# A change to a kernel

A Trainium2 kernel in raw Bass. Each change is traced through the code before it is run; then its result is given, and at the end why.

## The inputs

From the reference program:

~~~python
D_MODEL = 2048
BATCH = 1
SEQ = 256
DEPTH = 1
CHUNK = 64
EPS = 1e-6
RW_HEADS = 16
RW_HEAD_DIM = 64
RW_WIDTH = RW_HEADS * RW_HEAD_DIM
RW_DECAY_RANK = 64
RW_ICL_RANK = 64
RW_GATE_RANK = 160
RW_GN_EPS = 64e-5
RW_SPLITS = (RW_WIDTH, RW_WIDTH, RW_WIDTH, RW_DECAY_RANK, RW_ICL_RANK, RW_GATE_RANK)
RW_IN = 3 * RW_WIDTH + RW_DECAY_RANK + RW_ICL_RANK + RW_GATE_RANK
SA_HEADS = 16
SA_HEAD_DIM = 64
SA_WIDTH = SA_HEADS * SA_HEAD_DIM
SA_SCALE = SA_HEAD_DIM ** -0.5
KV_RANK = 256
IDX_HEADS = 8
IDX_DIM = 64
IDX_SCALE = (IDX_HEADS * IDX_DIM) ** -0.5
TOPK_MAX = 256
Q_BLOCK = 128
REL_BUCKETS = 32
REL_MAX_DIST = 1024
N_BRANCHES = 2
IN_SPLITS = (RW_IN, SA_WIDTH, KV_RANK, IDX_HEADS * IDX_DIM, IDX_DIM, IDX_HEADS, N_BRANCHES * D_MODEL)
IN_TOTAL = RW_IN + SA_WIDTH + KV_RANK + IDX_HEADS * IDX_DIM + IDX_DIM + IDX_HEADS + N_BRANCHES * D_MODEL
PEER_HEADS = 8
PEER_KEYS = 128
PEER_EXPERTS = PEER_KEYS * PEER_KEYS
PEER_QDIM = 256
PEER_HALF = PEER_QDIM // 2
def setup_inputs(seed=0):
    out = dict(first_inputs(seed))
    for name, value in second_inputs(seed + 1).items():
        if name != "x":
            out[name + "_2"] = value
    return out
def setup_inputs(seed=0):
    import zlib
    import numpy as np
    out = dict(_drawn_inputs(seed))
    spreads = {}
    factors = {'ln_x_w': 2.918,
     'kv_norm_g': 3.665,
     'a_out_norm_w_2': 4.53,
     'kv_norm_w_2': 4.888,
     'kv_f_bias_2': 2.699,
     'k_norm_w_2': 8.0,
     'b_norm_w_2': 4.749,
     'b_q_norm_w_2': 8.0,
     'b_out_norm_w_2': 6.084}
    for name, (base, spread) in spreads.items():
        noise = np.random.default_rng([zlib.crc32(name.encode()), seed]).standard_normal(out[name].shape)
        drawn = base * np.exp(spread * noise) if base else spread * noise
        out[name] = __import__('jax').numpy.asarray(drawn.astype(out[name].dtype))
    for name, factor in factors.items():
        out[name] = (out[name] * factor).astype(out[name].dtype)
    return out
~~~

## The kernel

This version passes the check below. Parts that the changes do not touch are left out, as marked.

~~~python
import math
import numpy as np
P = 128
T = 256
NT = T // P
D = 2048
KC = D // P
UNIT = 2048
SLOTS = 4
EPS = 1e-6
NEG = -1e30
TAKEN = -2e30
# ... lines 13 to 30 left out
PK = 128
# ... lines 32 to 38 left out
GROUP = {}
# ... lines 40 to 89 left out
def build(nc, dram, consts):
# ... lines 91 to 97 left out
    X = mybir.AxisListType.X
    ds = bass.ds
    sems = {}
    def S(name):
        if name not in sems:
            sems[name] = nc.alloc_semaphore(name)
        return sems[name]
    def older():
        kept = ("landed", "hi", "lo", "unit_used", "psum_free", "prev_in", "gate_out", "mb_out", "L_in", "T_out", "T_in", "X0_in")
        return [n for n in sems if not n.startswith(kept)]
    def retire(names):
        for n in names:
            nc.release_semaphore(sems.pop(n))
    nc.alloc_sbuf_tensor("arena", (P, (nc.sbuf_usable_end - 16512 - 64) // 4), F32)
    top = nc.sbuf_usable_end
    bump = [16512]
    names = [0]
    def sb(name, shape, dt=F32):
        n = int(np.prod(shape[1:])) * 4
        h = nc.alloc_sbuf_tensor_at(name, tuple(shape), dt, offset=bump[0])
        bump[0] += (n + 31) // 32 * 32
        assert bump[0] <= top, (name, bump[0], top)
        return h
    def over(name, shape, dt, offset):
        return nc.alloc_sbuf_tensor_at(name, tuple(shape), dt, offset=offset)
    PS = nc.alloc_psum_tensor("PS", (P, 8, 512), F32)
    lo_w = [over(f"lo_w{i}", (P, UNIT), F32R, bump[0] + i * UNIT * 4) for i in range(SLOTS)]
    ring = [sb(f"ring{i}", (P, UNIT)) for i in range(SLOTS)]
    hi_base = (top - SLOTS * UNIT * 4) // 32 * 32
    hi_w = [over(f"hi_w{i}", (P, UNIT), F32R, hi_base + i * UNIT * 4) for i in range(SLOTS)]
    x_at = bump[0]
    x = sb("x", (P, NT, D))
# ... lines 130 to 135 stand in the diff
    incl3 = sb("incl3", (P, 3, P))
    chunk = sb("chunk", (P, NCH))
    gcol = sb("gcol", (P, KC))
    rstat = sb("rstat", (P, 8))
    gcol2 = sb("gcol2", (P, KC))
    base = bump[0]
    def scratch(name, shape):
        return nc.dram_tensor(name, shape, F32).ap()
    def bcast(name, n=None, off=0):
        a = dram[name]
        n = n or int(np.prod(a.shape))
        return bass.AP(a.tensor, off, [[0, P], [1, n]])
    def cload(eng, dst, name, sem, rows=P):
        return eng.dma_start(dst, consts[name][0:rows]).then_inc(sem, 16)
    wst = dram["wstream"]
    def stream(sp, name):
        g0, n = GROUP[name], dict(STREAM)[name]
        n = min(n, GROUPS - 1 - g0)
        if n <= 0:
            return
        with sp.Fori(g0, g0 + n) as g:
            for s in range(SLOTS):
                sp.wait_ge(S("unit_used"), g * SLOTS + s + 1)
# ... lines 159 to 162 left out
    def split_hi(a, g, s):
        a.wait_ge(S(f"landed{s}"), g * 16 + 16)
        a.copy(hi_w[s][:, 0:HALF], ring[s][:, 0:HALF]).then_inc(S(f"hi{s}"), 1)
        a.copy(hi_w[s][:, HALF:UNIT], ring[s][:, HALF:UNIT]).then_inc(S(f"hi{s}"), 1)
    def split_lo(v, g, s):
        v.wait_ge(S(f"hi{s}"), g * 2 + 1)
        v.tensor_tensor(lo_w[s][:, 0:HALF], ring[s][:, 0:HALF], hi_w[s][:, 0:HALF].bitcast(F32), ALU.subtract)
        v.wait_ge(S(f"hi{s}"), g * 2 + 2)
        v.tensor_tensor(lo_w[s][:, HALF:UNIT], ring[s][:, HALF:UNIT], hi_w[s][:, HALF:UNIT].bitcast(F32), ALU.subtract)\
            .then_inc(S(f"lo{s}"), 1)
    def dense(t, name, n, kc, a_T, at=0):
        g0 = GROUP[name] + (at if kc == 16 else at // 2)
        n0 = chunks[0]
        def one(j, c, free):
# ... lines 177 to 179 left out
            for q in range(kc // 4):
# ... lines 181 to 183 left out
                for tt in range(NT):
                    for k in range(4):
                        kk = q * 4 + k
                        for p, (xa, wa) in enumerate(((0, hi_w), (0, lo_w), (1, hi_w))):
# ... lines 188 to 190 left out
                mm.then_inc(S("unit_used"), 1)
# ... lines 192 to 203 left out
    def evac(eng, split, name, n, kc, tiles, f, at=0, first=True, last=True,
# ... lines 205 to 213 left out
        def one(j, c, more=True):
# ... lines 215 to 218 left out
            if tiles:
                eng.wait_ge(S("unit_used"), j * (2 * per) + (u0 + per * (c + 1)))
# ... lines 221 to 246 left out
    def to(dst, off=0):
# ... lines 248 to 256 left out
    zs_at = bump[0]
    zs = sb("zs", (P, NT, 288))
    oT = sb("oT", (P, 8, T))
    keep = bump[0]
# ... lines 261 to 263 left out
    early, late, A1 = base, base + 3 * NT * HC * 4, bump[0]
# ... lines 265 to 367 left out
        hf, i = divmod(n, 2)
# ... lines 369 to 376 left out
    with nc.Block() as block:
        @block.sync
        def _(sp):
# ... lines 380 to 454 left out
            for u in range(LASTU):
                sp.wait_ge(S("unit_used"), u + 1)
# ... lines 457 to 501 left out
        def _(t):
            def quarter(u, g):
                slot, tt = u % SLOTS, g // 2
                if u < WIN:
                    m, q = divmod(u, SLOTS)
                    xo, kc = 0, KC
# ... lines 508 to 510 left out
                else:
                    m, q = WIN // SLOTS + 8, u - OUT
                    xo, kc = 0, KC
# ... lines 514 to 527 left out
                for k in range(2 * (g % 2), 2 * (g % 2) + 2):
                    kk_ = q * 4 + k
                    for p, (xa, wa) in enumerate(((hi_x, hi_w), (hi_x, lo_w), (lo_x, hi_w))):
# ... lines 531 to 533 left out
                if g == 3:
                    mm.then_inc(S("unit_used"), 1)
# ... lines 536 to 861 left out
        def _(a):
# ... lines 863 to 865 left out
            def arrive(m, dst, name):
                n = WIDTH.get(m, 512)
                a.wait_ge(S("unit_used"), 4 * m + 4)
# ... lines 869 to 873 left out
            def gate(m):
                c = m - 11
                a.wait_ge(S("unit_used"), 4 * m + 4)
# ... lines 877 to 941 left out
            def turned_y(n):
                hf, i = divmod(n, 2)
                a.wait_ge(S("ya_ps"), n + 1)
                a.copy(hi_x[:, 8 + 4 * hf:12 + 4 * hf, tile(i)], four((6, 7, 4, 7)[n])).then_inc(S("ya_hi"), 1)
            def turned_mixed(c):
                if c >= 2:
                    a.wait_ge(S("unit_used"), WIN + 13 + c)
                for tt in range(NT):
                    a.wait_ge(S("xm_turn"), 2 * c + tt + 1)
                    a.copy(hi_x[:, 4 * c:4 * c + 4, tile(tt)], four(3 + 2 * (c % 2) + tt)).then_inc(S("xm_hi"), 1)
            def first_chunk(c):
                for tt in range(NT):
                    a.wait_ge(S("x_T"), 2 * c + tt + 1)
                    a.copy(hi_x[:, 4 * c:4 * c + 4, tile(tt)], xT[:, 4 * c:4 * c + 4, tile(tt)]).then_inc(S("x_hi"), 1)
# ... lines 956 to 969 left out
            for U in range(1, LASTU + 1):
# ... lines 971 to 1048 left out
                if u in (73, 74):
                    if u == 73:
                        a.wait_ge(S("unit_used"), 74)
                        a.wait_ge(S("o_T"), 2)
                    k = slice(4 * (u - 73), 4 * (u - 73) + 4)
                    a.copy(hi_x[:, k], oT[:, k]).then_inc(S("o_hi"), 1)
# ... lines 1055 to 1157 left out
        def _(v):
# ... lines 1159 to 1173 left out
            def scores(tt):
# ... lines 1175 to 1178 left out
                for h in range(1, 8):
                    v.drain()
                    v.scalar_tensor_tensor(out=score[:, 0:w], in0=relu[:, h, 0:w], scalar=iwr[:, tt, h:h + 1],
                                           in1=score[:, 0:w], op0=ALU.mult, op1=ALU.add)
# ... lines 1183 to 1193 left out
            def penalty(tt):
# ... lines 1195 to 1197 left out
                v.tensor_scalar(pen[:, tt, 0:w], pen[:, tt, 0:w], NEG, None, ALU.add)
                v.drain()
            def maxima(p):
# ... lines 1201 to 1204 left out
                v.tensor_tensor(prob[:, :, 0:w], PS[:, 3:5, 0:w], bias[:, p % 4, :, 0:w], ALU.add)
                v.drain().then_inc(S("qk_read"), 1)
                v.tensor_tensor(prob[:, :, 0:w], prob[:, :, 0:w], pen[:, tt, 0:w].unsqueeze(1).broadcast_to((P, 2, w)), ALU.add)
                v.drain()
                v.tensor_reduce(dst_[:, 0, :], prob[:, :, 0:w], X, ALU.max)
# ... lines 1210 to 1220 left out
            def shift(m, k):
# ... lines 1222 to 1234 left out
                else:
                    v.drain()
                    v.tensor_tensor(src[:, :, 0:n], src[:, :, 0:n], pv_, ALU.add)
                    v.drain().then_inc(S("mixed"), 1)
            tt_ = v.tensor_tensor
            def keys_norm(n, k):
                kv_ = rkv_of(n)[1]
                if k == 0:
# ... lines 1243 to 1247 left out
                    v.tensor_reduce(s8[:, 0, :], h3(k4[:]), X, ALU.add).then_inc(S("kk_ss"), 1)
# ... lines 1249 to 1255 left out
            def rates(n):
# ... lines 1257 to 1262 left out
                v.scalar_tensor_tensor(out=aa[:], in0=aa[:], scalar=-1.0, in1=par[:, 1, :], op0=ALU.add, op1=ALU.mult)
                v.drain()
                v.scalar_tensor_tensor(out=k4[:], in0=aa[:], scalar=1.0, in1=rkv_of(n)[1], op0=ALU.add, op1=ALU.mult)
# ... lines 1266 to 1290 left out
            def bonus(n):
# ... lines 1292 to 1295 left out
                v.tensor_reduce(s8[:, 3 + n % 2, :], h3(k4[:]), X, ALU.add)
# ... lines 1297 to 1302 left out
            def solve(n, k):
# ... lines 1304 to 1307 left out
                for t_ in range(1 + 5 * k, 6 + 5 * k):
# ... lines 1309 to 1311 left out
                    v.tensor_reduce(Xs[:, :, t_], terms[:, :, 0:t_ + 1], X, ALU.add)
# ... lines 1313 to 1321 left out
            def joined(n):
                v.wait_ge(S("two_ps"), n + 1)
                for q in range(4):
                    tt_(one2[:, 2 * q:2 * q + 2].rearrange("p e (a c) -> p a e c", a=2),
                        PS[:, 5 + q // 2, (q % 2) * 256:(q % 2 + 1) * 256].rearrange("p (e a c) -> p a e c", e=2, a=2),
                        EM[:, q].rearrange("p a (e c) -> p a e c", e=2), ALU.add)
# ... lines 1328 to 1336 left out
            def moves(n):
                v.wait_ge(S("F_ps"), n + 1)
                tt_(FT[:, 0:3], FT[:, 0:3], PS[:, 5:8, 0:256].rearrange("p b (q k) -> p b q k", q=4), ALU.add)
                tt_(FT[:, 3], FT[:, 3], PS[:, 3, 0:256].rearrange("p (q k) -> p q k", q=4), ALU.add)
                v.drain().then_inc(S("F_sb"), 1)
            def center(n):
                r_, y_, v_ = rkv_of(n)
                v.wait_ge(S("Y_sb"), n + 1)
                v.tensor_reduce(s8[:, 6, :], h3(y_), X, ALU.add)
# ... lines 1346 to 1348 left out
                tt_(h3(y_), h3(y_), per_head(5), ALU.add)
# ... lines 1350 to 1352 left out
                v.tensor_reduce(s8[:, 5, :], h3(r_), X, ALU.add)
# ... lines 1354 to 1365 left out
            def finish_gate(n):
                r_, y_, v_ = rkv_of(n)
                tt_(y_, y_, lwlb[:, 1, :], ALU.add)
                v.drain()
                tt_(y_, y_, r_, ALU.add)
# ... lines 1371 to 1374 left out
            def turned_y(n):
# ... lines 1376 to 1378 left out
                tt_(lo_x[:, k, cs], PS[:, (6, 7, 4, 7)[n], :].rearrange("p (k c) -> p k c", k=4), hi_x[:, k, cs].bitcast(F32), ALU.subtract)
                v.drain().then_inc(S("ya_lo"), 1)
            def gated(u):
                c = (u - WIN) // 2
                m = WIN // SLOTS + c
                v.wait_ge(S("unit_used"), u + 1)
# ... lines 1385 to 1390 left out
                else:
# ... lines 1392 to 1399 left out
                    tt_(o, o, mb[c % 2][:], ALU.add)
                    v.drain().then_inc(S("mix_used"), 1)
            def turned_mixed(c):
                r = slice(4 * c, 4 * c + 4)
                for tt in range(NT):
                    v.wait_ge(S("xm_hi"), 2 * c + tt + 1)
                    v.tensor_tensor(lo_x[:, r, tt * P:(tt + 1) * P], PS[:, 3 + 2 * (c % 2) + tt, :].rearrange("p (k c) -> p k c", k=4),
                                    hi_x[:, r, tt * P:(tt + 1) * P].bitcast(F32), ALU.subtract).then_inc(S("xm_lo"), 1)
            v.wait_ge(S("x_gain"), 16)
            for c in range(4):
# ... lines 1410 to 1416 left out
                for tt in range(NT):
                    v.wait_ge(S("x_hi"), 2 * c + tt + 1)
                    v.tensor_tensor(lo_x[:, r, tt * P:(tt + 1) * P], xT[:, r, tt * P:(tt + 1) * P],
                                    hi_x[:, r, tt * P:(tt + 1) * P].bitcast(F32), ALU.subtract).then_inc(S("x_lo"), 1)
            v.wait_ge(S("masks_in"), 64)
            for U in range(1, LASTU + 1):
# ... lines 1423 to 1477 left out
                if u == 74:
                    v.wait_ge(S("o_hi"), 2)
                    v.tensor_tensor(lo_x[:, 0:8], oT[:], hi_x[:, 0:8].bitcast(F32), ALU.subtract)
# ... lines 1481 to 1524 left out
    bump[0] = base
    XQ = base + 3 * T * 4 + P * 4 + 4 * 8 * P * 4 + 2 * NT * D * 4
    hi_q = over("hi_q", (P, KC, T), F32R, XQ)
    lo_q = over("lo_q", (P, KC, T), F32R, XQ + KC * T * 4)
    qxT = over("qxT", (P, KC, T), F32, XQ + KC * T * 4)
# ... lines 1530 to 1534 left out
    with nc.Block() as block:
        @block.sync
        def _(sp):
            sp.dma_start(gcol[:], dram["norm_ffn_g"]).then_inc(S("wo_gain"), 16)
            for w in range(FIRST, LAST):
                sp.wait_ge(S("unit_used"), O0 + w + 1)
# ... lines 1541 to 1544 left out
        def _(t):
            def unit(w):
                m, q = divmod(w, SLOTS)
                X_w = (hi_x, lo_x) if w < QU else (hi_q, lo_q)
# ... lines 1549 to 1554 left out
                for tt in range(NT):
                    for k in range(4):
                        kk = q * 4 + k
                        for p, (xa, wa) in enumerate(((X_w[0], hi_w), (X_w[0], lo_w), (X_w[1], hi_w))):
                            mm = nc.tensor.matmul(PS[:, 2 * (m % 2) + tt, :], xa[:, kk, tile(tt)], wa[q][:, k * 512:(k + 1) * 512],
                                                  start=(kk == 0 and p == 0), stop=(kk == KC - 1 and p == 2))
                mm.then_inc(S("unit_used"), 1)
# ... lines 1562 to 1587 left out
        def _(v):
            lo = lambda w: split_lo(v, (O0 + w) // SLOTS, w % SLOTS)
            def residual(m):
                cs = slice(m * 512, (m + 1) * 512)
                v.wait_ge(S("unit_used"), O0 + 4 * m + 4)
                for tt in range(NT):
                    v.tensor_tensor(x[:, tt, cs], x[:, tt, cs], PS[:, 2 * (m % 2) + tt, :], ALU.add).then_inc(S(f"psum_free{tt}"), 1)
# ... lines 1595 to 1619 left out
    HK = PK // 2
    hot1 = sb("hot1", (P, 2, 8, P))
    hot2 = sb("hot2", (P, 2, 8, P))
    after_r3 = bump[0]
    GG = sb("GG", (P, T, HK))
    Q = over("Q", (P, NT, D), F32, after_r3)
    qT_ = over("qT_", (P, KC, T), F32, after_r3 + NT * D * 4)
    small_at = bump[0]
# ... lines 1628 to 1631 left out
    vals = sb("vals", (P, KC, PT))
    idx = sb("idx", (P, KC, PT), U32)
    idf = sb("idf", (P, KC, PT))
# ... lines 1635 to 1642 left out
    gg = lambda i: GG[:, :, i]
    hi_g = over("hi_g", (P, SLOTS, T), F32R, small_at)
    lo_g = over("lo_g", (P, SLOTS, T), F32R, small_at + SLOTS * T * 4)
    staged = over("staged", (P, 2, 8, HK), F32, small_at + SLOTS * T * 4)
    assert small_at + 2 * SLOTS * T * 4 <= hi_base
    other_G = scratch("other_G", (P, T, HK))
    back = [h[:].rearrange("p a q c -> p (a q c)").rearrange("p (n i) -> p n i", i=HK) for h in (hot1, hot2)]
    kept = x[:].rearrange("p t d -> p (t d)")
    assert XQ == after_r3 + 2 * NT * D * 4
    xq = hot2.rearrange("p a q c -> p (a q c)")
    qjunk = over("qjunk", (P, D), F32, small_at)
    Q0, QN, QF = GROUP["wq"] * SLOTS, 16, 3
    qx_at = lambda i: (i // 4, slice(4 * (i % 4), 4 * (i % 4) + 4))
    XF = (5, 6, 7, 8, 9, 10, 11, 12)
    KEYS_T, KEYS_S = (8, 10, 12), (9, 11, 13)
    fgain = hot1.rearrange("p a q c -> p (a q c)")
    junk = hot2.rearrange("p a q c -> p (a q c)")
    W0, A0 = GROUP["u0"] * SLOTS, GROUP["a_in"] * SLOTS
    EARLY = 3
    tile = lambda tt: slice(tt * P, (tt + 1) * P)
    V_ORDER = ([(tt, c) for tt in range(NT) for c in range(4)], [(tt, c) for c in range(4) for tt in range(NT)])
    NB, NK = T // 8, T // 32
    U_AT, V_AT = (0, 2 * HK), (HK, 3 * HK)
# ... lines 1666 to 1671 stand in the diff
    for hf, (marks, n) in enumerate(((AT_UNIT, 8), (AT_CHUNK, 32))):
        at = 0
        for m in marks:
            LATE[hf].append((m, at))
            at += n * (HK - m)
        assert at <= NT * D
    def rest(hf, j):
        (m, at), n = LATE[hf][j], (8, 32)[hf]
        return m, kept[:, at:at + n * (HK - m)].rearrange("p (n i) -> p n i", n=n)
    with nc.Block() as block:
        @block.sync
        def _(sp):
            def refill(g0, n):
                with sp.Fori(g0, g0 + n) as g:
                    for s in range(SLOTS):
                        sp.wait_ge(S("unit_used"), g * SLOTS + s + 1)
                        sp.dma_start(ring[s][:], wst[ds(g * SLOTS + SLOTS + s, 1)].rearrange("a p f -> p (a f)"))\
                            .then_inc(S(f"landed{s}"), 16)
            sp.dma_start(sk[:], dram["sub_keys"].rearrange("q h c n -> q (h c) n")).then_inc(S("sk_in"), 16)
            cload(sp, iota[:], "iota", S("sk_in"))
            sp.dma_start(x_saved, x[:]).then_inc(S("x_out"), 16)
            for w in range(QF, QN):
                sp.wait_ge(S("unit_used"), Q0 + w + 1)
                sp.dma_start(ring[w % SLOTS][:], wst[Q0 + w + SLOTS]).then_inc(S(f"landed{w % SLOTS}"), 16)
            def refill_unit(w):
                g, s = divmod(w, SLOTS)
                sp.wait_ge(S("unit_used"), W0 + w + 1)
# ... lines 1699 to 1703 left out
            for i in range(STEADY[0], HK):
                refill_unit(i)
                for j in at_unit(i):
# ... lines 1707 to 1718 left out
                sp.wait_ge(S(f"other_out{p}"), 16 * (NB // 2))
            load_back(0)
            refill(u1 + STEADY[1] // SLOTS - 2, 1)
            load_back(1)
            refill(u1 + STEADY[1] // SLOTS - 1, 1)
            for i in range(STEADY[1], HK):
                refill_unit(2 * HK + i)
                if i in AT_CHUNK[:NK - 2]:
                    k = AT_CHUNK.index(i)
                    sp.wait_ge(S("back_used"), k + 1)
                    load_back(k + 2)
            refill(v1, 4)
            sp.wait_ge(S("late"), NB + NK)
            sp.dma_start(x[:], x_saved).then_inc(S("x_again"), 16)
            for dst, name in ((gcol[:], "a_norm_w"), (gcol2[:], "norm_final_w")):
                sp.dma_start(dst, dram[name]).then_inc(S("xa_col"), 16)
            sp.wait_ge(S("back_used"), NK)
            sp.dma_start(fgain[:], bcast("norm_final_g")).then_inc(S("fgain"), 16)
            refill(v1 + 4, 12)
            for u in range(EARLY):
                sp.wait_ge(S("unit_used"), A0 + u + 1)
# ... lines 1740 to 1752 stand in the diff
                m.then_inc(S("unit_used"), 1)
            def burst(j):
                t.wait_ge(S("hot"), j + 1)
                t.wait_ge(S("gated"), j + 1)
                if j >= 2:
                    t.wait_ge(S("staged"), j - 1)
                for q in range(8):
                    m = nc.tensor.matmul(PS[:, 4 + 2 * (j % 2) + q // 4, q % 4 * PK:(q % 4 + 1) * PK], hot1[:, j % 2, q, :], hot2[:, j % 2, q, :],
                                         start=True, stop=True)
                m.then_inc(S("G"), 1)
            def v_unit(g, s, hf, first=False, last=False, order=(0, 1)):
                t.wait_ge(S(f"lo{s}"), g + (GROUP[f"v{hf}"] + 1))
                t.wait_ge(S("g_lo"), g * 4 + (hf * HK + s + 1))
                pairs = [(tt, c) for tt in order for c in range(4)]
                for tt, c in V_ORDER[hf] if last else pairs:
                    if first and c == 0:
                        if tt and hf == 0:
                            t.wait_ge(S("staged"), NB)
                        elif tt == 0:
                            t.wait_ge(S("gelu_free"), HK * (hf + 1) + 4)
                    for p, (ga, wa) in enumerate(((hi_g, hi_w), (hi_g, lo_w), (lo_g, hi_w))):
# ... lines 1774 to 1777 left out
                m.then_inc(S("unit_used"), 1)
            def q_unit(w):
# ... lines 1780 to 1784 left out
                for tt in range(NT):
                    for k in range(4):
                        kk = q * 4 + k
                        for p, (xa, wa) in enumerate(((hi_q, hi_w), (hi_q, lo_w), (lo_q, hi_w))):
                            mm = nc.tensor.matmul(PS[:, 2 * (m % 2) + tt, :], xa[:, kk, tt * P:(tt + 1) * P], wa[q][:, k * 512:(k + 1) * 512],
                                                  start=(kk == 0 and p == 0), stop=(kk == KC - 1 and p == 2))
                mm.then_inc(S("unit_used"), 1)
# ... lines 1792 to 1805 left out
                    for k in range(4):
                        m = nc.tensor.transpose(PS[:, 6 + tt, k * P:(k + 1) * P], Q[:, tt, (4 * c + k) * P:(4 * c + k + 1) * P], ident[:])
                    m.then_inc(S("pq_ps"), 1)
            def key_scores(c):
                if c == 0:
                    t.wait_ge(S("sk_in"), 32)
                for tt in range(NT):
                    t.wait_ge(S("pq_sb"), 2 * c + tt + 1)
                    for k in range(4):
                        m = nc.tensor.matmul(PS[:, 6 + tt, k * P:(k + 1) * P], qT_[:, 4 * c + k, tt * P:(tt + 1) * P], sk[:, 4 * c + k, :],
                                             start=True, stop=True)
                    m.then_inc(S("sc_ps"), 1)
            for w in range(QF, QN):
                q_unit(w)
                if w in XF:
                    turn_normed(XF.index(w))
                if w in KEYS_T:
                    turn_queries(KEYS_T.index(w))
                if w in KEYS_S:
                    key_scores(KEYS_S.index(w))
            t.wait_ge(S("xf_lo"), 8)
            for s in range(SLOTS):
# ... lines 1828 to 1834 stand in the diff
                    key_scores(3)
            for hf in range(2):
# ... lines 1837 to 1848 stand in the diff
                            for k in range(3):
                                m = nc.tensor.transpose(PS[:, 4 + tt, k * P:(k + 1) * P], route[:, tt, k].rearrange("p h k -> p (h k)"), ident[:])
                            m.then_inc(S("route_ps"), 1)
                if hf:
                    t.wait_ge(S("x_added"), 8)
                v_unit(0, 0, hf, first=True, order=(1, 0))
                for s in range(1, SLOTS):
                    v_unit(0, s, hf)
                with t.Fori(1, HK // 4 - 1) as g:
                    for s in range(SLOTS):
                        v_unit(g, s, hf)
                for s in range(SLOTS):
                    v_unit(HK // 4 - 1, s, hf, last=s == SLOTS - 1)
            def turn_next(c):
                t.wait_ge(S("x_added"), 12 if c == 0 else 16)
                for tt in range(NT):
                    if c >= 2:
                        t.wait_ge(S("xa_lo"), 2 * (c - 2) + tt + 1)
                    for k in range(4 * c, 4 * c + 4):
                        m = nc.tensor.transpose(PS[:, 4 + 2 * (c % 2) + tt, (k % 4) * P:(k % 4 + 1) * P], x[:, tt, k * P:(k + 1) * P], ident[:])
                    m.then_inc(S("xa_turn"), 1)
            def a_unit(u):
                t.wait_ge(S(f"lo{u}"), A0 // SLOTS + 1)
                t.wait_ge(S("xa_lo"), 2 * u + 2)
                for tt in range(NT):
                    for k in range(4):
                        kk = u * 4 + k
                        for p, (xa, wa) in enumerate(((hi_x, hi_w), (hi_x, lo_w), (lo_x, hi_w))):
                            m = nc.tensor.matmul(PS[:, tt, :], xa[:, kk, tile(tt)], wa[u][:, k * 512:(k + 1) * 512],
                                                 start=(kk == 0 and p == 0), stop=False)
                m.then_inc(S("unit_used"), 1)
# ... lines 1880 to 1887 left out
        def _(a):
            def hi(w):
                if w < 4 * HK + SLOTS:
                    split_hi(a, (W0 + w) // SLOTS, w % SLOTS)
            def high(i, hf):
                if i >= min(m for m, _ in LATE[hf]):
                    a.wait_ge(S("late"), NB + NK * hf)
                a.wait_ge(S("unit_used"), W0 + V_AT[hf] + i - 3)
                a.copy(hi_g[:, i % SLOTS, :], gg(i)).then_inc(S("g_hi"), 1)
# ... lines 1897 to 1901 left out
            def stage(j):
# ... lines 1903 to 1906 left out
                a.copy(staged[:, j % 2], PS[:, b:b + 2, :].rearrange("p b (n i) -> p (b n) i", i=PK)[:, :, HK:PK])
# ... lines 1908 to 1920 left out
            a.nop().then_inc(S("gelu_free"), 4)
# ... lines 1922 to 1927 left out
            for w in range(QF, QN):
                m, q = divmod(w, SLOTS)
                if q == 3:
                    a.wait_ge(S("xf_rstd"), 1)
                    a.wait_ge(S("unit_used"), Q0 + w + 1)
                    a.mul(Q[:, 1, m * 512:(m + 1) * 512], PS[:, 2 * (m % 2) + 1, :], rstat[:, 5:6]).then_inc(S("psum_free1"), 1)
                if w in XF:
# ... lines 1935 to 1937 left out
                    a.copy(hi_x[:, r, tt * P:(tt + 1) * P], xT[:, r, tt * P:(tt + 1) * P]).then_inc(S("xf_hi"), 1)
                if w in KEYS_T:
                    queries(KEYS_T.index(w))
                if w in KEYS_S:
                    scores_in(KEYS_S.index(w))
                if 7 <= w + SLOTS < QN:
                    split_hi(a, (Q0 + w + SLOTS) // SLOTS, w % SLOTS)
                elif QN <= w + SLOTS < QN + 3:
                    hi(w + SLOTS - QN)
            queries(3)
            hi(3)
            scores_in(3)
            for hf in range(2):
                for i in range(HK):
                    if hf == 0:
                        for j in at_unit(i):
                            stage(j)
                            if j + 2 < NB:
                                gate(j + 2)
                    if i == HK - 1:
                        if hf == 0:
                            a.wait_ge(S("G_product"), NB)
                        else:
# ... lines 1961 to 1967 stand in the diff
                    if hf == 0 and i in (15, 31):
                        a.wait_ge(S("top_diff"), i // 16 + 1)
                        a.activation(route[:, i // 16, 2], route[:, i // 16, 2], ACT.Exp).then_inc(S("top_exp"), 1)
                    if hf == 0 and i == ROUTED:
                        for tt in range(NT):
                            a.wait_ge(S("route_ps"), tt + 1)
                            a.copy(R3[:, :, tt * P:(tt + 1) * P], PS[:, 4 + tt, 0:3 * P].rearrange("p (k c) -> p k c", k=3))
                        a.drain().then_inc(S("R3"), 1)
                        gate(0)
                        gate(1)
                for i in range(HK):
                    if i + 2 < HK:
                        high(i + 2, hf)
                    hi(V_AT[hf] + i + SLOTS - 1)
            def turned_next(c):
                for tt in range(NT):
                    a.wait_ge(S("xa_T"), 2 * c + tt + 1)
                    a.copy(hi_x[:, 4 * c:4 * c + 4, tile(tt)], xT[:, 4 * c:4 * c + 4, tile(tt)]).then_inc(S("xa_hi"), 1)
            def squares(tt, k):
                a.activation(junk, x[:, tt, :], ACT.Square, accum_out=rstat[:, tt:tt + 1])
                a.drain()
                a.activation(rstat[:, 2 + tt:3 + tt], rstat[:, tt:tt + 1], ACT.Sqrt, bias=EPS, scale=1.0 / D)\
                    .then_inc(S("xa_sq"), 1)
            turned_next(0)
            a.wait_ge(S("x_added"), 16)
            squares(0, 0)
            turned_next(1)
            squares(1, 0)
            turned_next(2)
            turned_next(3)
            hi(4 * HK + 3)
            for tt in range(NT):
                a.wait_ge(S("x_normed"), tt + 1)
                squares(tt, 1)
        @block.gpsimd
        def _(g):
            for w in range(AT_UNIT[0]):
                split_lo(g, (W0 + w) // SLOTS, w % SLOTS)
        @block.vector
        def _(v):
# ... lines 2008 to 2013 stand in the diff
                if j >= 2:
                    v.wait_ge(S("G"), j - 1)
                v.tensor_tensor(hot2[:, j % 2], all_, wide(1), ALU.is_equal)
                v.tensor_tensor(hot1[:, j % 2], all_, wide(0), ALU.is_equal)
                v.drain().then_inc(S("hot"), 1)
            def product(j):
                m, late_ = rest(0, j)
                v.wait_ge(S("G"), j + 1)
                v.wait_ge(S("gelu_free"), m + 4)
                b = 4 + 2 * (j % 2)
                got = PS[:, b:b + 2, :].rearrange("p b (n i) -> p (b n) i", i=PK)
                o = GG[:, 8 * j:8 * j + 8, 0:m]
                v.tensor_copy(late_, got[:, :, m:HK])
                v.tensor_tensor(o, o, got[:, :, 0:m], ALU.mult).then_inc(S("G_product"), 1)
            def product_back(k):
                m, late_ = rest(1, k)
                if k == 0:
                    v.wait_ge(S("x_out"), 32)
                v.wait_ge(S(f"back{k % 2}"), 16 * (k // 2) + 16)
                v.wait_ge(S("gelu_free"), HK + m + 4)
                o = GG[:, 32 * k:32 * k + 32, 0:m]
                v.tensor_copy(late_, back[k % 2][:, :, m:HK])
                v.tensor_tensor(o, o, back[k % 2][:, :, 0:m], ALU.mult).then_inc(S("back_used"), 1)
            def late(j, hf):
                if j == 0:
                    v.wait_ge(S("gelu_free"), HK * (hf + 1) + 4)
                (m, late_), n = rest(hf, j), (8, 32)[hf]
                o = GG[:, n * j:n * j + n, m:HK]
                v.tensor_tensor(o, o, late_, ALU.mult).then_inc(S("late"), 1)
            def low(i, hf):
                v.wait_ge(S("g_hi"), HK * hf + i + 1)
                v.tensor_tensor(lo_g[:, i % SLOTS, :], gg(i), hi_g[:, i % SLOTS, :].bitcast(F32), ALU.subtract)\
# ... lines 2046 to 2051 left out
            for w in range(QF, QN):
                m, q = divmod(w, SLOTS)
                if q == 3:
                    v.wait_ge(S("unit_used"), Q0 + w + 1)
# ... lines 2056 to 2063 left out
                if w in XF:
# ... lines 2065 to 2071 left out
                    v.tensor_tensor(lo_x[:, r, cs], xT[:, r, cs], hi_x[:, r, cs].bitcast(F32), ALU.subtract).then_inc(S("xf_lo"), 1)
# ... lines 2073 to 2084 left out
            for tt in range(NT):
                for k in range(KC):
# ... lines 2087 to 2094 left out
                v.tensor_tensor(cand, v2[:, :, 0, :].unsqueeze(3).broadcast_to((P, PH, PT, PT)),
                                v2[:, :, 1, :].unsqueeze(2).broadcast_to((P, PH, PT, PT)), ALU.add)
# ... lines 2097 to 2101 left out
                v.drain().then_inc(S("top_diff"), 1)
                v.tensor_scalar(pp[:, 0], pos[:], 4, None, ALU.logical_shift_right)
                v.tensor_scalar(pp[:, 1], pos[:], 15, None, ALU.bitwise_and)
                v.drain()
                v.tensor_copy(ppf[:], pp[:])
                for c in range(2):
                    v.drain()
                    v.tensor_tensor(oneh, ppf[:, c].unsqueeze(3).broadcast_to((P, PH, PT, PT)),
                                    iota[:, 0:PT].unsqueeze(1).unsqueeze(1).broadcast_to((P, PH, PT, PT)), ALU.is_equal)
                    v.drain()
                    v.tensor_tensor(oneh, oneh, i2[:, :, c, :].unsqueeze(2).broadcast_to((P, PH, PT, PT)), ALU.mult)
                    v.drain()
                    v.tensor_reduce(route[:, tt, c], oneh, X, ALU.add)
                v.wait_ge(S("top_exp"), tt + 1)
                v.tensor_reduce(zsum[:, 0, :], route[:, tt, 2], X, ALU.add)
                v.drain()
                v.reciprocal(zsum[:, 1, :], zsum[:, 0, :])
                v.drain()
                v.tensor_tensor(route[:, tt, 2], route[:, tt, 2], zsum[:, 1, :].unsqueeze(2).broadcast_to((P, PH, PT)), ALU.mult)
                v.drain().then_inc(S("route"), 1)
            v.wait_ge(S("R3"), 1)
            build(0)
# ... lines 2124 to 2129 stand in the diff
                            if j + 2 < NB:
                                build(j + 2)
                    elif i in AT_CHUNK:
                        product_back(AT_CHUNK.index(i))
                    if i == HK - 1:
                        v.drain()
                        if hf == 0:
                            v.wait_ge(S("other_out0"), 8 * NB)
                            v.wait_ge(S("other_out1"), 8 * NB)
# ... lines 2139 to 2144 stand in the diff
                        low(i + 2, hf)
                    if 1 <= i <= 8:
                        for j in range((4, 1)[hf] * (i - 1), (4, 1)[hf] * i):
                            late(j, hf)
                    if i < HK - 1:
                        lo(V_AT[hf] + i + SLOTS - 1)
                v.wait_ge(S("x_again"), 16 * (hf + 1))
                for b, (tt, c) in enumerate(V_ORDER[hf]):
                    if b < 7:
                        v.wait_ge(S("v_bank"), 7 * hf + b + 1)
                    else:
                        v.wait_ge(S("unit_used"), W0 + V_AT[hf] + HK)
                    o = x[:, tt, c * 512:(c + 1) * 512]
                    v.tensor_tensor(o, o, PS[:, 4 * tt + c, :], ALU.add).then_inc(S("x_added"), 1)
                if hf == 0:
                    lo(V_AT[hf] + HK + 2)
            def turned_next(c):
                r = slice(4 * c, 4 * c + 4)
                for tt in range(NT):
                    v.wait_ge(S("xa_turn"), 2 * c + tt + 1)
                    v.tensor_tensor(xT[:, r, tile(tt)], PS[:, 4 + 2 * (c % 2) + tt, :].rearrange("p (k c) -> p k c", k=4),
                                    gcol[:, r].unsqueeze(2).broadcast_to((P, 4, P)), ALU.mult).then_inc(S("xa_T"), 1)
                for tt in range(NT):
                    v.wait_ge(S("xa_hi"), 2 * c + tt + 1)
                    v.tensor_tensor(lo_x[:, r, tile(tt)], xT[:, r, tile(tt)], hi_x[:, r, tile(tt)].bitcast(F32), ALU.subtract)\
# ... lines 2170 to 2179 left out
            lo(4 * HK + 2)
# ... lines 2181 to 2188 left out
            lo(4 * HK + 3)
# ... lines 2190 to 2217 left out
    bump[0] = base
# ... lines 2219 to 2222 left out
    fl = [over(f"fl{i}", (P, NT, 512), F32R, bump[0] - (6 - i) * 4096) for i in range(2)]
    fh = [sb(f"fh{i}", (P, NT, 512), F32R) for i in range(2)]
    row = [sb(f"row{i}", (P, 512)) for i in range(2)]
    sig = over("sig", (P, NT, 512), F32, bump[0])
    lu = sb("lu", (P, NT, 512))
    lt = sb("lt", (P, NT, 512))
    dm_r = over("dm_r", (P, LEV + 2, P), F32R, bump[0])
# ... lines 2230 to 2243 left out
    assert bump[0] <= hi_base, bump[0] - hi_base
# ... lines 2245 to 2248 left out
    hi_k = over("hi_k", (P, KC, T), F32R, base + 2 * NT * D * 4)
    lo_k = over("lo_k", (P, KC, T), F32R, base + 3 * NT * D * 4)
# ... lines 2251 to 2261 left out
    with nc.Block() as block:
        @block.sync
        def _(sp):
# ... lines 2265 to 2267 left out
            for u in range(EARLY, LASTU):
                sp.wait_ge(S("unit_used"), U0 + u + 1)
# ... lines 2270 to 2277 left out
        def _(t):
            def unit(u):
                m, q = divmod(u, SLOTS)
                t.wait_ge(S(f"lo{q}"), (U0 + u) // SLOTS + 1)
                X_u = (hi_x, lo_x)
# ... lines 2283 to 2285 left out
                for tt in range(NT):
# ... lines 2287 to 2292 left out
                    for k in range(4):
                        kk = q * 4 + k
                        for p, (xa, wa) in enumerate(((X_u[0], hi_w), (X_u[0], lo_w), (X_u[1], hi_w))):
                            mm = nc.tensor.matmul(o, xa[:, kk, tt * P:(tt + 1) * P],
                                                  wa[q][:, k * 512:(k + 1) * 512],
                                                  start=(kk == 0 and p == 0), stop=(kk == KC - 1 and p == 2))
                mm.then_inc(S("unit_used"), 1)
# ... lines 2300 to 2392 left out
        def _(a):
# ... lines 2394 to 2398 left out
            def arrive(m):
                c, kind = divmod(m, 3)
                s = c % 2
                a.wait_ge(S("unit_used"), U0 + 4 * m + 4)
# ... lines 2403 to 2450 left out
            def gate(c):
                a.wait_ge(S("unit_used"), U0 + GU + 4 * c + 4)
# ... lines 2453 to 2456 left out
            def turned(k):
                for tt in range(NT):
                    a.wait_ge(S("ho_turn"), 2 * k + tt + 1)
                    a.copy(hi_x[:, 4 * k:4 * k + 4, tt * P:(tt + 1) * P],
# ... lines 2461 to 2529 left out
        def _(v):
            both = lambda ap: ap.unsqueeze(1).broadcast_to((P, NT, 512))
            lo = lambda u: split_lo(v, (U0 + u) // SLOTS, u % SLOTS)
            def forget(c, k):
                f, kk, l = fz[c % 2], hk[c % 2], both(row[c % 2][:])
                if k == 0:
# ... lines 2536 to 2538 left out
                    v.tensor_scalar(f[:], f[:], 80.0, 0.0, ALU.add, ALU.min)
# ... lines 2540 to 2546 left out
                elif k == 4:
                    v.wait_ge(S("h_ln"), c + 1)
                    v.tensor_tensor(f[:], f[:], lt[:], ALU.add)
# ... lines 2550 to 2558 left out
            def tick(n):
                if 0 <= n < HN:
# ... lines 2561 to 2566 left out
                    v.tensor_tensor(AM[:, 0:4], AM[:, 0:4], AM[:, 4:8], ALU.add)
                    v.drain()
                    v.tensor_tensor(AM[:, 0:2], AM[:, 0:2], AM[:, 2:4], ALU.add)
                    v.drain()
                    v.tensor_tensor(AS[:, n % 2, :], AM[:, 0], AM[:, 1], ALU.add).then_inc(S("h_AS"), 1)
# ... lines 2572 to 2601 left out
            def turned(k):
                for tt in range(NT):
                    v.wait_ge(S("ho_hi"), 2 * k + tt + 1)
                    r, cs = slice(4 * k, 4 * k + 4), slice(tt * P, (tt + 1) * P)
                    v.tensor_tensor(lo_x[:, r, cs], PS[:, 3 + 2 * (k % 2) + tt, :].rearrange("p (k c) -> p k c", k=4),
                                    hi_x[:, r, cs].bitcast(F32), ALU.subtract).then_inc(S("ho_lo"), 1)
            def residual(m):
                v.wait_ge(S("unit_used"), U0 + 4 * m + 4)
                j = m - 16
                cs = chunk_of(j)[1]
                for tt in range(NT):
                    v.tensor_tensor(x[:, tt, cs], x[:, tt, cs], PS[:, bank(m, tt), :], ALU.add).then_inc(S(f"psum_free{tt}"), 1)
# ... lines 2614 to 2671 left out
    bump[0] = base + 4 * NT * D * 4
# ... lines 2673 to 2675 left out
    assert bump[0] == fxend
# ... lines 2677 to 2684 left out
    wf_at = bump[0]
# ... lines 2686 to 2689 left out
    assert bump[0] <= hi_base, bump[0] - hi_base
    wf = over("wf", (P, KC, HH), F32, wf_at)
    hi_f = over("hi_f", (P, KC, HH), F32R, wf_at + 1024)
    lo_f = over("lo_f", (P, KC, HH), F32R, wf_at + 2048)
# ... lines 2694 to 2698 left out
    assert wf_at + 5696 <= bump[0]
# ... lines 2700 to 2712 left out
    with nc.Block() as block:
        @block.sync
        def _(sp):
# ... lines 2716 to 2718 left out
            for w in range(KB, KL):
                sp.wait_ge(S("unit_used"), KU0 + w + 1)
# ... lines 2721 to 2733 left out
        def _(t):
            def unit(u):
# ... lines 2736 to 2742 left out
                for tt in range(NT):
                    for k in range(4):
                        kk = q * 4 + k
                        for p, (xa, wa) in enumerate(((hi_x, hi_w), (hi_x, lo_w), (lo_x, hi_w))):
                            mm = nc.tensor.matmul(PS[:, 2 * (m % 2) + tt, :], xa[:, kk, tt * P:(tt + 1) * P],
                                                  wa[q][:, k * 512:(k + 1) * 512],
                                                  start=(kk == 0 and p == 0), stop=(kk == KC - 1 and p == 2))
                mm.then_inc(S("unit_used"), 1)
# ... lines 2751 to 2797 left out
            def unit_kv(w):
# ... lines 2799 to 2803 left out
                for tt in range(NT):
                    for k in range(4):
                        kk = q * 4 + k
                        for p, (xa, wa) in enumerate(((hi_k, hi_w), (hi_k, lo_w), (lo_k, hi_w))):
                            mm = nc.tensor.matmul(PS[:, kbank(m, tt), :], xa[:, kk, tt * P:(tt + 1) * P],
                                                  wa[q][:, k * 512:(k + 1) * 512],
                                                  start=(kk == 0 and p == 0), stop=(kk == KC - 1 and p == 2))
                mm.then_inc(S("unit_used"), 1)
            def forget_gates():
                t.wait_ge(S("wf_split"), 1)
                for k in range(KC):
                    for p, (fa, xa) in enumerate(((hi_f, hi_k), (lo_f, hi_k), (hi_f, lo_k))):
                        m = nc.tensor.matmul(PS[0:HH, 4, 0:T], fa[:, k, :], xa[:, k, :],
                                             start=(k == 0 and p == 0), stop=(k == KC - 1 and p == 2))
# ... lines 2818 to 2862 left out
        def _(a):
# ... lines 2864 to 2899 left out
            def turned(k):
                for tt in range(NT):
                    a.wait_ge(S("o_turn"), 2 * k + tt + 1)
                    a.copy(hi_x[:, 4 * k:4 * k + 4, tt * P:(tt + 1) * P],
                           PS[:, 4 + 2 * (k % 2) + tt, :].rearrange("p (k c) -> p k c", k=4)).then_inc(S("o_hi"), 1)
            def turned_next(i):
                tt, j = divmod(i, 4)
                a.wait_ge(S("xb_turn"), i + 1)
                a.copy(hi_x[:, 4 * j:4 * j + 4, tt * P:(tt + 1) * P], PS[:, 4 + j, :].rearrange("p (k c) -> p k c", k=4))\
# ... lines 2909 to 2915 left out
            for w in range(KB, KL):
                m, q = divmod(w, SLOTS)
                if q == 3:
                    a.wait_ge(S("kv_rstd"), 1)
                    a.wait_ge(S("unit_used"), KU0 + w + 1)
# ... lines 2921 to 2944 left out
            for u in range(LASTU):
# ... lines 2946 to 2948 left out
                if q == SLOTS - 1 and u < QU:
                    a.wait_ge(S("unit_used"), U0 + u + 1)
                    q_squares(m)
                if q == SLOTS - 1 and QU <= u < AU:
                    c = m - 4
                    a.wait_ge(S("unit_used"), U0 + u + 1)
# ... lines 2955 to 2978 left out
        def _(v):
# ... lines 2980 to 2983 left out
            def scores(h):
# ... lines 2985 to 2987 left out
                for c0, c1, n in ((0, P, h), (P, 3 * P, HH + h)):
                    m = v.tensor_tensor_reduce(out=fp[:, h % 2, c0:c1], in0=PS[:, 5, c0:c1], in1=hide[:, c0:c1], scale=1.0,
                                               scalar=3e38, op0=ALU.add, op1=ALU.min, accum_out=fs[:, 0, n:n + 1])
# ... lines 2991 to 3013 left out
            def turned(k):
                for tt in range(NT):
                    v.wait_ge(S("o_hi"), 2 * k + tt + 1)
                    r, cs = slice(4 * k, 4 * k + 4), slice(tt * P, (tt + 1) * P)
                    v.tensor_tensor(lo_x[:, r, cs], PS[:, 4 + 2 * (k % 2) + tt, :].rearrange("p (k c) -> p k c", k=4),
                                    hi_x[:, r, cs].bitcast(F32), ALU.subtract).then_inc(S("o_lo"), 1)
# ... lines 3020 to 3028 left out
            def gates():
                v.wait_ge(S("fz_turn"), 1)
                for tt in range(NT):
                    v.scalar_tensor_tensor(out=lf[:, 0, tt, :], in0=PS[:, 5, tt * HH:(tt + 1) * HH], scalar=rstat[:, 4 + tt:5 + tt],
                                           in1=fb[:], op0=ALU.mult, op1=ALU.add)
# ... lines 3034 to 3039 left out
            def k_squares(m):
# ... lines 3041 to 3047 left out
                v.tensor_reduce(stat(0)[:, :, 4 * m:4 * m + 4], fsq[:].rearrange("p t (h c) -> p t h c", c=P), X, ALU.add)\
# ... lines 3049 to 3055 left out
            def turned_next(i):
# ... lines 3057 to 3059 left out
                v.tensor_tensor(lo_x[:, r, cs], PS[:, 4 + j, :].rearrange("p (k c) -> p k c", k=4), hi_x[:, r, cs].bitcast(F32),
# ... lines 3061 to 3071 left out
            for w in range(KB, KL):
                m, q = divmod(w, SLOTS)
                if q == 3:
                    v.wait_ge(S("unit_used"), KU0 + w + 1)
# ... lines 3076 to 3084 left out
                if w == 6:
                    v.wait_ge(S("f_log"), 1)
                    v.tensor_tensor(lf[:, 3], lf[:, 1], lf[:, 2], ALU.add)
# ... lines 3088 to 3100 left out
            for u in range(LASTU):
# ... lines 3102 to 3128 left out
                if q == SLOTS - 1 and u >= AU:
                    v.wait_ge(S("unit_used"), U0 + u + 1)
                    cs = slice((m - 8) * 512, (m - 7) * 512)
                    for tt in range(NT):
                        v.tensor_tensor(x[:, tt, cs], x[:, tt, cs], PS[:, 2 * (m % 2) + tt, :], ALU.add)\
# ... lines 3134 to 3142 left out
def layout(inputs):
# ... lines 3144 to 3148 left out
    u = a["peer_u"][0].reshape(PK, PK, KC, P).transpose(1, 3, 2, 0).reshape(PK, P, UNIT)
# ... lines 3150 to 3161 left out
    col = lambda g: np.ascontiguousarray(g.reshape(KC, P).T)
# ... lines 3163 to 3178 left out
    d["f_w"] = kv[:, 2 * D:].reshape(KC, P, HH).transpose(1, 0, 2)
# ... lines 3180 to 3195 left out
~~~

## The check

Each version is built for the chip and then run in the instruction-level simulator with its race detector on. The run must end, and the outputs must be finite and agree with the reference within bounds. A version can fail by a data race, a semaphore race, a deadlock, NaN or inf, wrong values, a read of memory that it has not written, or a refusal by the build. The simulator fills memory that was never written with NaN and refuses most reads of bytes that still belong to an earlier tile. The race detector takes semaphore waits and drains, with what follows from them, as order. Queue order serves between TensorE's matmuls and transposes, except in the row-tile case below; on another engine it does not order a compute instruction's write after an earlier compute instruction's read, whatever the distance. It also counts as data races, when nothing orders them, two engines on one PSUM bank and 32-partition quadrant, reads included; two matmuls from different row tiles of one tiling mode into one bank and quadrant; and two Pool instructions in which different Q7 cores both read or both write the same 16 partitions, the cores being counted from each operand's start partition. A wait on an engine's compute instruction covers its earlier compute instructions. Most reads of SBUF or PSUM bytes last written under another tensor's name are refused, padding included.

## Change 1, to the kernel above

~~~diff
--- before.py
+++ after.py
@@ -130,6 +130,7 @@
     lo_x = over("lo_x", (P, KC, T), F32R, bump[0])
     xT = sb("xT", (P, KC, T))
     hi_x = over("hi_x", (P, KC, T), F32R, bump[0])
+    both_x = over("both_x", (P, 2, KC, T), F32R, bump[0] - KC * T * 4)
     spare_at = bump[0]
     bump[0] += KC * T * 4
     ident = sb("ident", (P, P))
@@ -1666,6 +1667,7 @@
     ROUTED, STEADY = 37, (36, 48)
     AT = [40 * KC + 364 * j // NB for j in range(NB)]
     AT_UNIT = [at // KC for at in AT]
+    PAIRED = (AT_UNIT[0], 0)
     at_unit = lambda i: [j for j in range(NB) if AT_UNIT[j] == i]
     AT_CHUNK = [48 + 2 * k for k in range(NK)]
     LATE = [[], []]
@@ -1740,13 +1742,18 @@
                 sp.dma_start(ring[u][:], wst[A0 + SLOTS + u]).then_inc(S(f"landed{u}"), 16)
         @block.tensor
         def _(t):
-            def u_unit(g, s, hf, between=()):
+            def u_unit(g, s, hf, paired, between=()):
                 t.wait_ge(S("gelu_free"), g * 4 + (hf * HK + s + 1))
                 t.wait_ge(S(f"lo{s}"), g + (GROUP[f"u{hf}"] + 1))
                 for k in range(KC):
                     for j in between:
                         if AT[j] % KC == k:
                             burst(j)
+                    if paired:
+                        nc.tensor.matmul(PS[:, s, :].rearrange("p (a c) -> p a c", a=2), hi_w[s][:, k * P:(k + 1) * P], both_x[:, :, k, :],
+                                         start=k == 0, stop=False)
+                        m = nc.tensor.matmul(PS[:, s, 0:T], lo_w[s][:, k * P:(k + 1) * P], hi_x[:, k, :], start=False, stop=k == KC - 1)
+                        continue
                     for p, (wa, xa) in enumerate(((hi_w, hi_x), (hi_w, lo_x), (lo_w, hi_x))):
                         m = nc.tensor.matmul(PS[:, s, 0:T], wa[s][:, k * P:(k + 1) * P], xa[:, k, :],
                                              start=(k == 0 and p == 0), stop=(k == KC - 1 and p == 2))
@@ -1828,7 +1835,7 @@
                 if s % 2 == 0:
                     for tt in range(NT):
                         t.wait_ge(S(f"psum_free{tt}"), chunks[0] + 3 + s // 2)
-                u_unit(0, s, 0)
+                u_unit(0, s, 0, False)
                 if s == 0:
                     turn_queries(3)
                 if s == 1:
@@ -1837,12 +1844,12 @@
                 if hf:
                     for s in range(SLOTS):
                         t.wait_ge(S("x_added"), s + 1)
-                        u_unit(0, s, hf)
+                        u_unit(0, s, hf, True)
                 with t.Fori(1, STEADY[hf] // SLOTS) as g:
                     for s in range(SLOTS):
-                        u_unit(g, s, hf)
+                        u_unit(g, s, hf, hf == 1)
                 for i in range(STEADY[hf], HK):
-                    u_unit(i // 4, i % 4, hf, at_unit(i) if hf == 0 else ())
+                    u_unit(i // 4, i % 4, hf, i >= PAIRED[hf], at_unit(i) if hf == 0 else ())
                     if hf == 0 and i == ROUTED:
                         for tt in range(NT):
                             t.wait_ge(S("route"), tt + 1)
@@ -1961,7 +1968,10 @@
                             a.wait_ge(S("back_used"), NK)
                         high(0, hf)
                         high(1, hf)
-                    a.wait_ge(S("unit_used"), W0 + U_AT[hf] + i + 1)
+                    if i >= PAIRED[hf]:
+                        a.wait_ge(S("u_sum"), (HK - PAIRED[0]) * hf + i - PAIRED[hf] + 1)
+                    else:
+                        a.wait_ge(S("unit_used"), W0 + U_AT[hf] + i + 1)
                     a.activation(gg(i), PS[:, i % SLOTS, 0:T], ACT.Gelu).then_inc(S("gelu_free"), 1)
                     if U_AT[hf] + i:
                         hi(U_AT[hf] + i + SLOTS - 1)
@@ -2008,6 +2018,10 @@
             def lo(w):
                 if AT_UNIT[0] <= w < 4 * HK + SLOTS:
                     split_lo(v, (W0 + w) // SLOTS, w % SLOTS)
+            def u_sum(i, hf):
+                if i >= PAIRED[hf]:
+                    v.wait_ge(S("unit_used"), W0 + U_AT[hf] + i + 1)
+                    v.tensor_reduce(PS[:, i % SLOTS, 0:T], PS[:, i % SLOTS, :].rearrange("p (a c) -> p c a", a=2), X, ALU.add).then_inc(S("u_sum"), 1)
             def build(j):
                 wide = lambda k: R3[:, k, 8 * j:8 * j + 8].unsqueeze(2).broadcast_to((P, 8, PK))
                 all_ = iota[:].unsqueeze(1).broadcast_to((P, 8, PK))
@@ -2124,6 +2138,7 @@
             build(1)
             for hf in range(2):
                 for i in range((ROUTED, 1)[hf], HK):
+                    u_sum(i - 1, hf)
                     if hf == 0:
                         for j in at_unit(i):
                             product(j)
@@ -2139,6 +2154,7 @@
                         low(0, hf)
                         low(1, hf)
                     lo(U_AT[hf] + i + SLOTS - 2)
+                u_sum(HK - 1, hf)
                 lo(V_AT[hf] + 2)
                 for i in range(HK):
                     if i + 2 < HK:
~~~

### Trace

1. Hunks in the diff's order.
 - Allocation: `both_x`, (P,2,KC,T) F32R, at `bump[0] - KC*T*4`, over `lo_x` and `hi_x`.
 - Constants: `PAIRED = (AT_UNIT[0], 0)`.
 - `u_unit`: a `paired` argument; one matmul over `PS[:, s, :]` (512 columns) with `both_x[:, :, k, :]` moving, then one of `lo_w` by `hi_x` into columns 0:T.
 - First half's group 0: `u_unit(0, s, 0, False)`.
 - Callers: second half paired throughout; first half paired from `i >= PAIRED[0]`.
 - ScalarE: the gelu waits on new semaphore `u_sum` for paired units.
 - VectorE: helper `u_sum(i, hf)` reduces bank `i % SLOTS` from (2,256) to 256 columns in place.
 - VectorE loop: `u_sum(i - 1, hf)` at the head of each trip.
 - VectorE after the loop: `u_sum(HK - 1, hf)`.

2. Addresses of `both_x`. `lo_x = over(..., bump[0])` sits at A, `xT = sb(...)` also at A and moves the pointer by KC*T*4 = 16*256*4 = 16384 bytes, so `hi_x` sits at A+16384. `both_x` starts at A+16384-16384 = A and spans 32768 bytes. Index 0 is `lo_x`'s bytes, index 1 is `hi_x`'s. No space is added, as the old pointer step over `hi_x` remains.

3. Arithmetic. Columns 0:256 of the bank receive hi_w·lo_x plus lo_w·hi_x; columns 256:512 receive hi_w·hi_x. Their sum equals the old three products. The `start=k == 0` matmul covers all 512 columns and sets their bits; the later `lo_w` matmul with `start=False` adds onto 0:256. The Trainium skill's PSUM page says a matmul without first_mm adds where the bit is set, so the values are correct. No matmul that writes the upper half has a stop, but the same page states that last_mm has no observable effect on hardware.

4. Operand legality. The output is one 2 KiB bank, 512 fp32. The moving operand is 2 runs of 256 elements, 512 columns, with the step KC*T inside a partition and inside `both_x`'s row. The reduce reads one fp32 PSUM input and writes fp32 PSUM from VectorE, which is allowed. In place, output c overwrites only input (0,c), read for that same output, so later outputs lose nothing. No build refusal shows here.

5. Semaphore count of `u_sum`. HK = 64, AT[0] = 640, AT_UNIT[0] = 40, so PAIRED = (40, 0). First half: the loop starts at ROUTED = 37 with `u_sum(36)`, which does nothing; trips 41 to 63 do units 40 to 62, and the tail does 63: 24 increments. ScalarE at i = 40 waits for 0+0+1 = 1, at i = 63 for 24. Second half: trips 1 to 63 do units 0 to 62, the tail 63; ScalarE at i = 0 waits for 24+0+1 = 25, and at 63 for 88. The total is 24+64 = 88. The counts match.

6. Can the new waits form a cycle? Take first half, trip 45. `u_sum(44)` needs unit 44, which needs `gelu_free` for unit 40 and `lo` of slot 0. Unit 40's gelu needs `u_sum(40)`, done in trip 41; the split of unit 44 was made in trip 42 by `lo(U_AT[hf] + i + SLOTS - 2)` = `lo(44)`. Bursts inside unit 44 need `hot(j+1)`, built after `product(j-2)`, which lies in trip 44 or earlier. ScalarE's `stage` comes before its gelu wait in the trip, so `staged` is not held behind it. `product(j)` with m = 45 waits for `gelu_free` 49, meaning gelus 0 to 44; gelu 44 needs `u_sum(44)`, already issued at this trip's head.

7. The last trip, i = 63. ScalarE waits `G_product` or `back_used`, then issues `high(0)` and `high(1)`, then waits for `u_sum(63)`. VectorE's `low(0)`, `low(1)` themselves wait only for `g_hi`, raised before that wait, and the first half's `other_out0` and `other_out1` waits ahead of them need stages made in trip 62 or earlier; `high(1, 0)` asks for unit 64+1-3 = 62 finished units. Then `lo(65)` needs `hi(65)`, issued after gelu 62, which needs `u_sum(62)` at this trip's head. `u_sum(63)` follows. No cycle appears.

8. Races in PSUM. VectorE reads bank s after `unit_used`; ScalarE reads after `u_sum`, carried by the reduce itself; TensorE rewrites bank s after `gelu_free`. The bursts use banks 4 to 7, away from 0 to 3. At the second half's start, unit s now writes the whole of bank s, and `t.wait_ge(S("x_added"), s + 1)` follows VectorE's read of the whole bank `4 * tt + c` in `V_ORDER[0]`, which begins with (0,0) to (0,3). Every pair is ordered.

9. Who writes `both_x`'s bytes, under that name, before its first read? The printed writers in this block are `a.copy(hi_x[:, r, ...], xT[...]).then_inc(S("xf_hi"), 1)` and `v.tensor_tensor(lo_x[:, r, cs], ...).then_inc(S("xf_lo"), 1)`. They write as `hi_x` and as `lo_x`. The diff contains three mentions of `both_x`: the allocation, and one read in `u_unit`; correction: that is two, and neither is a write.

10. Could the two names be the same tensor? `over` calls `nc.alloc_sbuf_tensor_at(name, ...)`, so `both_x` is a separate allocation at the same address, not a view by `rearrange` or `bitcast`. By contrast, `back`, `junk`, `fgain` and `kept` are made from `hot1[:]`, `hot2` and `x[:]` by rearrange and keep their owner. The overlay `lo_w` on `ring` is written as `lo_w` by `split_lo` before matmuls read it, and `lo_x` on `xT` likewise. The check refuses most reads of bytes last written under another tensor's name. The first such read is unit 40 of the first half, at k = 0: `both_x[:, :, 0, :]` takes bytes last written as `lo_x` and `hi_x`. It happens on every schedule, and ordering by `xf_lo` does not alter the owner.

11. Weighing. Arithmetic, counts, bank ordering and operand shapes all close. The single fault is the read through the alias, certain and met at unit 40, before the altered gelu path yields anything. The forecast is a refused read of memory that still belongs to other tensors.

Verdict before the run: it reads memory that it has not written, or goes out of bounds (chance of passing: 9 in 100).

### Result

The version read memory that it had not written, or went out of bounds.

~~~text
RuntimeError: Attempt to read data for sbuf tensor both_x_65 (id: 23) accessed memory that's potentially conflicting with
  - lo_x_62 (line 122, 
~~~

## Trying a fix

Steps 9 to 11 found this fault. The message's reader is `both_x_65` and the conflicting owner `lo_x_62`, line 122; the list is cut there, and `hi_x` is likely next. The repair must give both halves and the paired read one owner, so `lo_x` and `hi_x` become views.

~~~diff
--- before.py
+++ after.py
@@ -128,8 +128,8 @@
     x_at = bump[0]
     x = sb("x", (P, NT, D))
-    lo_x = over("lo_x", (P, KC, T), F32R, bump[0])
+    both_x = over("both_x", (P, 2, KC, T), F32R, bump[0])
+    lo_x = both_x[:, 0]
     xT = sb("xT", (P, KC, T))
-    hi_x = over("hi_x", (P, KC, T), F32R, bump[0])
-    both_x = over("both_x", (P, 2, KC, T), F32R, bump[0] - KC * T * 4)
+    hi_x = both_x[:, 1]
     spare_at = bump[0]
     bump[0] += KC * T * 4
~~~

Every write through `lo_x` or `hi_x` now belongs to `both_x`, at unchanged addresses and with no extra space; `xT` still overlays the low half as before. All eight `xf_lo` increments precede the paired reads. The risks are a left-out line that needs a tensor handle instead of a view, and a hidden objection to the 512-column group whose upper half gets no stop. Both look smaller than the likelihood of passing. Chance of passing: 82 in 100.

The patched version stopped with an error in the simulator.

~~~text
RuntimeError: an output partially overlaps an input of the same instruction, and the engine reads and writes as it goes rather than reading the whole input first, so it would read bytes it has already written. Use disjoint tensors, an exact alias, or a layout whose writes trail its reads.
~~~

### A second try, on top of the first

The first fault is gone, since no foreign owner is named now, and another that it hid shows: an output partly overlaps its own input. The message names no tensor or line. The new instruction that fits is the reduce in `u_sum`: it reads all 512 columns of bank `i % SLOTS` and writes columns 0:T of that bank. Output c replaces input (0,c), last needed for that output, so the values would survive in order. Step 4 accepted it on that ground, but the message asks for disjoint tensors, an exact alias, or a layout whose writes trail its reads, and this overlap was refused. The output needs another home. `gg(i)` fits: it is free until gelu i, which then reads and writes it as an exact alias. A PSUM pair for `tensor_tensor` would break the limit of one PSUM tensor input.

~~~diff
--- before.py
+++ after.py
@@ -1973,5 +1973,5 @@
                     else:
                         a.wait_ge(S("unit_used"), W0 + U_AT[hf] + i + 1)
-                    a.activation(gg(i), PS[:, i % SLOTS, 0:T], ACT.Gelu).then_inc(S("gelu_free"), 1)
+                    a.activation(gg(i), gg(i) if i >= PAIRED[hf] else PS[:, i % SLOTS, 0:T], ACT.Gelu).then_inc(S("gelu_free"), 1)
                     if U_AT[hf] + i:
                         hi(U_AT[hf] + i + SLOTS - 1)
@@ -2022,5 +2022,5 @@
                 if i >= PAIRED[hf]:
                     v.wait_ge(S("unit_used"), W0 + U_AT[hf] + i + 1)
-                    v.tensor_reduce(PS[:, i % SLOTS, 0:T], PS[:, i % SLOTS, :].rearrange("p (a c) -> p c a", a=2), X, ALU.add).then_inc(S("u_sum"), 1)
+                    v.tensor_reduce(gg(i), PS[:, i % SLOTS, :].rearrange("p (a c) -> p c a", a=2), X, ALU.add).then_inc(S("u_sum"), 1)
             def build(j):
                 wide = lambda k: R3[:, k, 8 * j:8 * j + 8].unsqueeze(2).broadcast_to((P, 8, PK))
~~~

The reduce now reads PSUM and writes SBUF, and the gelu waits for `u_sum`. The new VectorE write to `gg(i)` is the risk. In the second half it follows `unit_used`, hence `g_lo`, `g_hi` and `late` of the first half. Products touch only columns below m, after `gelu_free`. Counts and space stay as they were. A left-out reader of `GG`, or an objection to the unstopped upper columns, remains possible. Chance of passing: 85 in 100.

The patched version passed the check.

The run confirms both patches together; the version was not run on a chip. They cure the naming and overlap faults and add no wait. The 88 paired gelus now read `gg(i)` in SBUF instead of PSUM. The first patch changes only the owner of the bytes: the addresses read and written stay the same. "Free until gelu i" is too wide: in the second half `high` and `low` of the first still read `gg(i)`, but before its `unit_used` count. No other place needs mending.

## Why change 1 failed

The check's rule decides the first stop: most reads of bytes last written under another tensor's name are refused, this matmul's among them, whatever the order. Before the change, the matmuls read `hi_x` and `lo_x` under the names that wrote them.

The second stop has its own rule, given in its message: an output that partially overlaps an input of the same instruction is refused where the engine would read bytes it has already written, and the message asks for disjoint tensors, an exact alias, or a layout whose writes trail its reads. The run refused the in-place reduce, 512 columns in and 256 out. Before the change the gelu read PSUM and wrote `gg(i)`, two disjoint places. The reduce into `gg(i)` is disjoint, and the gelu on `gg(i)` is an exact alias.

On a chip, not run, only the checker should object: operands are start addresses and steps, the data is in place, and TensorE waits `t.wait_ge(S("xf_lo"), 8)` before these reads.

The trace in hindsight. The forecast was right, and by the right cause for the first stop; steps 9 and 10 decided it and hold. Recounted: 16384 bytes, AT_UNIT[0] = 40, 24 and 88 increments of `u_sum`, `gelu_free` 49, 62 units for `high(1, 0)`, `lo(65)`. Step 11 took the alias for the single fault, but the first try's run showed a second: step 4 cleared the in-place reduce because output c overwrites only input (0,c), and the simulator refused that overlap. The patched version moves the output to `gg(i)`; its pass bears out the counts and the bank ordering.

To carry over. When a change lays a new tensor over existing buffers to read them in one access, check under which allocation the bytes were last written: views sliced from one allocation pass this check, while most reads through a second allocation at the same address are refused, unless the bytes are first written under its own name, as `lo_w` over `ring` is. When an instruction writes into its own input, check also that the two are disjoint, an exact alias, or laid out so that the writes trail the reads, as the simulator judges it.
